# A change to a kernel

A Trainium2 kernel in Tile. Each change is traced through the code before it is run; then its result is given, and at the end why.

## The inputs

From the reference program:

~~~python
D_MODEL = 1024
BATCH = 1
SEQ = 1024
DEPTH = 1
MLSTM_HEADS = 4
MLSTM_WIDTH = D_MODEL
MLSTM_HEAD_DIM = MLSTM_WIDTH // MLSTM_HEADS
MLSTM_CHUNK = 128
CONV_WIDTH = 4
S5_WIDTH = D_MODEL // 2
S5_GROUP = 16
S5_GROUPS = S5_WIDTH // S5_GROUP
S5_STATE = 64
DT_MIN = 0.001
DT_MAX = 0.1
N_BRANCHES = 2
NORM_EPS = 1e-6
IN_TOTAL = 3 * MLSTM_WIDTH + 2 * MLSTM_HEADS + 2 * S5_WIDTH + N_BRANCHES * D_MODEL
kernel_name = "hybrid_mlstm_s5_gated_block"
_first_inputs = setup_inputs
_narrow_inputs = setup_inputs
~~~

The reference program's inputs, by name, type and shape:

~~~text
x: float32 [1, 1024, 1024]
norm_pre_g: float32 [1, 1024]
w_in: float32 [1, 1024, 6152]
conv_w: float32 [1, 4, 1024]
conv_b: float32 [1, 1024]
w_q: float32 [1, 4, 256, 256]
w_k: float32 [1, 4, 256, 256]
w_v: float32 [1, 4, 256, 256]
b_i: float32 [1, 4]
b_f: float32 [1, 4]
head_g: float32 [1, 1024]
skip_a: float32 [1, 1024]
w_a_out: float32 [1, 1024, 1024]
lam_re: float32 [1, 32, 64]
lam_im: float32 [1, 32, 64]
log_dt: float32 [1, 32]
B_re: float32 [1, 32, 64, 16]
B_im: float32 [1, 32, 64, 16]
C_re: float32 [1, 32, 16, 64]
C_im: float32 [1, 32, 16, 64]
D_skip: float32 [1, 32, 16]
w_glu: float32 [1, 512, 512]
b_glu: float32 [1, 512]
w_b_out: float32 [1, 512, 1024]
w_o: float32 [1, 1024, 1024]
norm_post_g: float32 [1, 1024]
~~~

## The kernel

This version passes the check below. Parts that the changes do not touch are left out, as marked.

~~~python
import math
from collections import deque
from contextlib import ExitStack
import concourse.bass as bass
import concourse.tile as tile
from concourse import mybir
from concourse._compat import with_exitstack
from concourse.masks import make_identity
F32 = mybir.dt.float32
F32R = mybir.dt.float32r
I32 = mybir.dt.int32
AF = mybir.ActivationFunctionType
ALU = mybir.AluOpType
PSUM = bass.MemoryType.PSUM
P = 128
L = 1024
D = 1024
KT = D // P
H = 4
DH = 256
NCH = 8
G = 32
GP = 16
NS = 64
NG = 16
TS = 8
DV = DH + 2
EPS = 1e-6
NEG = -1.0e30
OFF_U, OFF_Z, OFF_O, OFF_IF, OFF_UB, OFF_ZB, OFF_G = 0, 1024, 2048, 3072, 3080, 3592, 4104
@with_exitstack
def hybrid_block(ctx, tc, x, norm_pre_g, w_in, conv_w, conv_b, w_q, w_k, w_v, b_i, b_f, head_g,
# ... lines 33 to 36 left out
    V, A, PE, PL, SY = nc.vector, nc.scalar, nc.tensor, nc.gpsimd, nc.sync
    def sbpool(name, bufs=1):
        return tc.tile_pool(name=name, bufs=bufs, reuse_waits="tile")
    main = ctx.enter_context(sbpool("main"))
    wp = ctx.enter_context(sbpool("wp", 2))
    ps = ctx.enter_context(tc.tile_pool(name="ps", bufs=1, space=PSUM))
    def bank():
        return ps.tile([P, 512], F32, tag="pp", bufs=3, name="pp")
    def mbank():
        return ps.tile([P, 512], F32, tag="pm", bufs=5, name="pm")
    dscr = ctx.enter_context(tc.tile_pool(name="dscr", bufs=1, space=bass.MemoryType.DRAM))
    t1_d = dscr.tile([D, L], F32, name="t1_d")
    t2_d = dscr.tile([D, L], F32, name="t2_d")
    zb_d = dscr.tile([512, L], F32, name="zb_d")
    yg_d = dscr.tile([512, L], F32, name="yg_d")
    gb_d = dscr.tile([D, L], F32, name="gb_d")
    pa_d = dscr.tile([D, L], F32, name="pa_d")
    yh_d = dscr.tile([768, L], F32, name="yh_d")
    yl_d = dscr.tile([768, L], F32, name="yl_d")
    cs_d = dscr.tile([D, L], F32, name="cs_d")
    sz_d = dscr.tile([D, L], F32, name="sz_d")
    so_d = dscr.tile([L, D], F32, name="so_d")
    int_d = dscr.tile([32, P], F32, name="int_d")
    nm_d = dscr.tile([32, P], F32, name="nm_d")
    ident = main.tile([P, P], F32, name="ident")
    make_identity(nc, ident)
    halfm = main.tile([P, 8], F32, name="halfm")
    PL.memset(halfm, -0.5)
    pending = deque()
    def store(dst, src):
        pending.append(lambda: SY.dma_start(dst, src))
    stage2 = []
    early = []
    def defer(f, n=1):
        stage2.append([n, f])
    def step2():
        old = list(stage2)
        stage2.clear()
        for n, f in old:
            if n > 1:
                stage2.append([n - 1, f])
            else:
                f()
    def flush2():
        while stage2:
            step2()
    def tick():
        while pending:
            pending.popleft()()
    xh = [main.tile([P, L], F32R, tag=f"xh{k}", name=f"xh{k}") for k in range(KT)]
    xl = [main.tile([P, L], F32R, tag=f"xl{k}", name=f"xl{k}") for k in range(KT)]
    def dma_w(parts, kt, ncol):
        if ncol == 768:
            raws = []
            for c0, ps_ in ((0, parts[:2]), (512, parts[2:])):
                raw = wp.tile([P, kt, 256 * len(ps_)], F32, tag="wr", name="wr")
# ... lines 93 to 99 left out
        for k0 in range(0, kt, step):
            n = min(step, kt - k0)
            raw = wp.tile([P, n, ncol], F32, tag="wr", name="wr")
# ... lines 103 to 110 left out
    def split_w(kt, ncol, raws):
        wh = wp.tile([P, kt, ncol], F32R, tag="wh", name="wh")
        wl = wp.tile([P, kt, ncol], F32R, tag="wl", name="wl")
        for k0, n, raw, c0, w in raws:
            hi = wh[:, k0:k0 + n, c0:c0 + w]
            A.activation(hi, raw, AF.Copy)
            V.tensor_tensor(wl[:, k0:k0 + n, c0:c0 + w], raw, hi.bitcast(F32), op=ALU.subtract)
        return wh, wl
# ... lines 119 to 122 left out
    def plan(key, parts, kt, ncol):
        order.append((key, parts, kt, ncol))
    def fetch():
        if order and not raw_q:
            key, parts, kt, ncol = order.popleft()
            raw_q.append((key, kt, ncol, dma_w(parts, kt, ncol)))
    def pump():
        if not ready:
            fetch()
            if raw_q:
                key, kt, ncol, raws = raw_q.popleft()
                ready.append((key, split_w(kt, ncol, raws)))
        pending.append(fetch)
    def take(key, ahead=True):
        pump()
        k, w = ready.popleft()
        assert k == key, (k, key)
        if ahead:
            pump()
        return w
    def win_piece(off, n=256):
        return [w0[:, off:off + n]]
    def dot3(o, lh, ll, rh, rl, k, first, last):
        PE.matmul(o, lh, rh, start=first, stop=False)
        PE.matmul(o, lh, rl, start=False, stop=False)
        PE.matmul(o, ll, rh, start=False, stop=last)
    def proj_cm(o, w, mcol, rh, rl, sl, ks=None, first=True, last=True):
        wh, wl = w
        ks = list(range(len(rh))) if ks is None else ks
        for i, k in enumerate(ks):
            dot3(o, wh[:, i, mcol:mcol + P], wl[:, i, mcol:mcol + P], rh[k][:, sl], rl[k][:, sl], k,
                 first and i == 0, last and i == len(ks) - 1)
    def proj_tm(o, lhs_h, lhs_l, w, c0, n, nk):
        wh, wl = w
        for k in range(nk):
            dot3(o, lhs_h(k), lhs_l(k), wh[:, k, c0:c0 + n], wl[:, k, c0:c0 + n], k, k == 0,
                 k == nk - 1)
    HS = [slice(0, 512), slice(512, 1024)]
    fillers = deque()
    def run(u):
        tick()
        pre, body = u
        if pre:
            pre()
        if fillers and fillers[0][0]:
            fillers[0][0]()
            fillers[0] = (None,) + fillers[0][1:]
        while early:
            early.pop(0)()
        new = len(stage2)
        body()
        fresh = stage2[new:]
        del stage2[new:]
        step2()
        stage2.extend(fresh)
    def fill(n=1):
        for _ in range(n):
            if fillers:
                run(fillers.popleft())
    def unit(body, pre=None):
        return (pre, body)
    for i in range(1):
# ... lines 185 to 187 left out
    for i in range(1, 8):
        plan(("g", i), win_piece(OFF_G + 256 * i), KT, 256)
    for i in range(2):
        plan(("zb", i), win_piece(OFF_ZB + 256 * i), KT, 256)
    plan("glu", [w_glu[0]], 4, 512)
    for i in range(2):
        plan(("yb", i), [w_b_out[0][:, 512 * i:512 * i + 512]], 4, 512)
    for h in range(H):
        if h == 0:
            plan(("o", 0), [w0[:, OFF_O:OFF_O + 256], w0[:, OFF_IF:OFF_IF + 8]], KT, 264)
        else:
            plan(("o", h), win_piece(OFF_O + DH * h), KT, 256)
        plan(("u", h), win_piece(OFF_U + DH * h), KT, 256)
        plan(("z", h), win_piece(OFF_Z + DH * h), KT, 256)
        plan(("qkv", h), [w_q[0, h], w_k[0, h], w_v[0, h]], 2, 768)
    for i in range(4):
        plan(("ya", i), [w_a_out[0][0:768, 256 * i:256 * i + 256]], 6, 256)
    plan("ya3", [w_a_out[0][768:1024, :]], 2, 1024)
    for i in range(4):
        plan(("wo", i), [w_o[0][:, 256 * i:256 * i + 256]], KT, 256)
    pa = ExitStack()
    gp_ = pa.enter_context(sbpool("gp", 3))
    prep = ExitStack()
    xp = prep.enter_context(sbpool("xp", 8))
    ssx = xp.tile([P, NCH], F32, tag="ssx", bufs=1, name="ssx")
    def load_x(t):
        xt = xp.tile([P, D], F32, tag="xt", name="xt")
        SY.dma_start(xt, x[0, t * P:(t + 1) * P, :])
        return xt
    def norm_x(t, xt):
        s = ssx[:, t:t + 1]
        jk = xp.tile([P, D], F32, tag="junk", bufs=2, name="junk")
        A.activation(jk, xt, AF.Square, accum_out=s)
        PL.tensor_scalar(s, s, 1.0 / D, EPS, op0=ALU.mult, op1=ALU.add)
        PL.tensor_tensor(s, s, halfm[:, 0:1], op=ALU.pow)
        V.tensor_scalar(xt, xt, s, None, op0=ALU.mult)
    def evac_x(hf, k, pt):
        A.activation(xh[k][:, HS[hf]], pt, AF.Copy, scale=gpre[:, k:k + 1])
        V.scalar_tensor_tensor(xl[k][:, HS[hf]], pt, gpre[:, k:k + 1],
                               xh[k][:, HS[hf]].bitcast(F32), op0=ALU.mult, op1=ALU.subtract)
    def trans_x(hf, k, xts):
        pt = mbank()
        for t in range(4):
            PE.transpose(pt[:, t * P:(t + 1) * P], xts[t][:, k * P:(k + 1) * P], ident)
        evac_x(hf, k, pt)
    def spill_tanh(o, dst):
        t = gp_.tile([P, 512], F32, tag="tg", bufs=3, name="tg")
        A.activation(t, o, AF.Tanh, scale=0.5)
        store(dst, t)
    cur = {}
    def g_unit(i, m, hf):
        if m == 0 and hf == 0:
            cur["g"] = take(("g", i))
        o = bank()
        proj_cm(o, cur["g"], m * P, xh, xl, HS[hf])
        ct = 2 * i + m
        dst = (t1_d if ct < 8 else t2_d)[(ct % 8) * P:(ct % 8 + 1) * P, HS[hf]]
        spill_tanh(o, dst)
    def zb_unit(i, m, hf):
        if m == 0 and hf == 0:
            cur["zb"] = take(("zb", i))
        o = bank()
        proj_cm(o, cur["zb"], m * P, xh, xl, HS[hf])
        t = gp_.tile([P, 512], F32, tag="tg", bufs=3, name="tg")
        A.activation(t, o, AF.Tanh, scale=0.5)
        V.scalar_tensor_tensor(t, t, 1.0, o, op0=ALU.add, op1=ALU.mult)
        ct = 2 * i + m
        store(zb_d[ct * P:(ct + 1) * P, HS[hf]], t)
    xts = [load_x(t) for t in range(4)]
    NPAR = 68
    prow = xp.tile([NPAR, P], F32, tag="prow", bufs=1, name="prow")
    r0 = 0
    for src, n in ((norm_pre_g, 8), (conv_w, 32), (conv_b, 8), (head_g, 8), (skip_a, 8), (b_glu, 4)):
        src = src[0]
        src = src.rearrange("j (k p) -> (j k) p", p=P) if len(src.shape) == 2 else \
            src.rearrange("(k p) -> k p", p=P)
        SY.dma_start(prow[r0:r0 + n, :], src)
# ... lines 265 to 267 left out
    par = main.tile([P, NPAR], F32, name="par")
    gpre, cw, cb = par[:, 0:8], par[:, 8:40].rearrange("p (j k) -> p j k", j=4), par[:, 40:48]
    pts = [bank() if k < 3 else mbank() for k in range(KT)]
    for i in range(24):
        PE.transpose(pts[i % 4][:, :P], ident, ident)
    for t in range(4):
        norm_x(t, xts[t])
        for k in range(KT):
            PE.transpose(pts[k][:, t * P:(t + 1) * P], xts[t][:, k * P:(k + 1) * P], ident)
        if t == 2:
# ... lines 278 to 280 left out
    hg, sk, bgl = par[:, 48:56], par[:, 56:64], par[:, 64:68]
    for k in range(KT):
        evac_x(0, k, pts[k])
        if k == 1:
            pump()
    V.tensor_scalar(par[:, 48:64], par[:, 48:64], 0.25, None, op0=ALU.mult)
    V.tensor_scalar(bgl, bgl, 0.5, None, op0=ALU.mult)
    for t in range(4):
        norm_x(t + 4, xts2[t])
    run(unit(lambda: g_unit(0, 0, 0)))
    for k in range(4):
        trans_x(1, k, xts2)
    run(unit(lambda: g_unit(0, 1, 0)))
    for k in range(4, 8):
        trans_x(1, k, xts2)
    for m in range(2):
        run(unit(lambda: g_unit(0, m, 1)))
    prep.close()
    s5 = ExitStack()
    sp = s5.enter_context(sbpool("sp"))
    ut, u0s = {}, {}
    def b4k(name, shape, bufs=1, tag=None):
        return sp.tile(list(shape), F32, tag=tag or name, bufs=bufs, name=name)
    def ub_unit(pc, j):
        if j == 0:
            cur["ub"] = take(("ub", pc))
            for q in range(2):
                u0s[2 * pc + q] = b4k("u0", (P, 8, TS, NG), 4)
        o = bank()
        proj_tm(o[:, :256], lambda k: xh[k][:, j::TS], lambda k: xl[k][:, j::TS], cur["ub"], 0, 256,
                KT)
        for q in range(2):
            A.copy(u0s[2 * pc + q][:, :, j, :],
                   o[:, q * P:(q + 1) * P].rearrange("p (g m) -> p g m", m=NG))
    def ut_half(b, hb):
        if hb == 0:
            ut[b] = b4k("ut", (P, 8, P), 4)
        pt = mbank()
        for g in range(4):
            PE.transpose(pt[:, g * P:(g + 1) * P],
                         u0s[b][:, 4 * hb + g].rearrange("p j m -> p (j m)"), ident)
        A.copy(ut[b][:, 4 * hb:4 * hb + 4].rearrange("p g c -> p (g c)"), pt)
    ub_steps = deque((pc, j) for pc in range(2) for j in range(TS))
    def ubstep():
        if ub_steps:
            pc, j = ub_steps.popleft()
            run(unit(lambda: ub_unit(pc, j)))
            if pc and j % 2:
                ut_half(j // 4, j // 2 % 2)
    def small(name, shape=(P, GP)):
        return sp.tile(list(shape), F32, name=name, tag=name)
    prm = sp.tile([GP, 3, P], F32, name="prm", tag="w_i")
# ... lines 333 to 342 left out
    craw = sp.tile([P, 2, 2, P], F32, name="craw", tag="w_r")
# ... lines 344 to 352 left out
    for _ in range(4):
        ubstep()
    pt = mbank()
    for j in range(3):
        PE.transpose(pt[:, j * GP:(j + 1) * GP], prm[:, j, :], ident[:GP, :GP])
    lri = small("lri", (P, 3, GP))
    V.tensor_copy(lri.rearrange("p a b -> p (a b)"), pt[:, :3 * GP])
    lr, li, ld = lri[:, 0, :], lri[:, 1, :], lri[:, 2, :]
    pt = mbank()
    for j in range(2):
        for gh in range(2):
# ... lines 364 to 369 left out
    ubstep()
    def tt(o, a, b, op):
        V.tensor_tensor(o, a, b, op=op)
    def mul(o, a, b):
        tt(o, a, b, ALU.mult)
    magic = 12582912.0
    def pexp(o, a, n):
# ... lines 377 to 425 left out
    mul(tq, li, li)
    tt(den, den, tq, ALU.add)
    V.reciprocal(den, den)
    V.tensor_scalar(nr, a_r, -1.0, None, op0=ALU.add)
    mul(q_r, nr, lr)
    mul(tq, a_i, li)
    tt(q_r, q_r, tq, ALU.add)
    mul(q_r, q_r, den)
    mul(q_i, a_i, lr)
    mul(tq, nr, li)
    tt(q_i, q_i, tq, ALU.subtract)
    mul(q_i, q_i, den)
    ubstep()
    cm_t = [small("cm0", (P, GP * NG))]
    def cmul(o_r, o_i, xr, xi, yr, yi, t=None, t2=None):
# ... lines 441 to 448 left out
        mul(t, xi, yi)
        tt(o_r, o_r, t, ALU.subtract)
        t2 = t if t2 is None else t2
        mul(o_i, xr, yi)
        mul(t2, xi, yr)
        tt(o_i, o_i, t2, ALU.add)
    def bc(a, shape):
        return a.to_broadcast(shape)
# ... lines 457 to 480 left out
    for k in range(1, 10):
# ... lines 482 to 485 left out
        mul(tq, pi_, pi_)
        tt(nrm, nrm, tq, ALU.add)
        V.tensor_scalar(nrm, nrm, -0.5, 1.5, op0=ALU.mult, op1=ALU.add)
        mul(pr, pr, nrm)
# ... lines 490 to 492 left out
    eye2 = small("eye2", (32, NG))
    tt(eye2, ident[:32, 0:NG], ident[:32, NG:2 * NG], ALU.add)
    ddm = small("ddm", (32, GP, NG))
    mul(ddm, bc(dd.unsqueeze(2), [32, GP, NG]), bc(eye2.unsqueeze(1), [32, GP, NG]))
    for i in range(1, 8):
        for hf in range(2):
            for m in range(2):
                fillers.append(unit(lambda i=i, m=m, hf=hf: g_unit(i, m, hf)))
    for i in range(2):
        for hf in range(2):
            for m in range(2):
                fillers.append(unit(lambda i=i, m=m, hf=hf: zb_unit(i, m, hf)))
    st = {}
    fl = "p g c -> p (g c)"
    def s5_pre(b):
# ... lines 508 to 521 left out
        mul(tv, c_i, pi_)
        tt(v_r, v_r, tv, ALU.subtract)
        mul(v_n, c_n, pi_)
        mul(tv, c_i, pr_)
        tt(v_n, v_n, tv, ALU.subtract)
        ec_r, ec_i = b4k("ec_r", (P, 4, P)), b4k("ec_i", (P, 4, P))
        PL.memset(ec_r[:, :, 0:1], 1.0)
# ... lines 529 to 541 left out
    def s5_w(b):
        q = st[b]
        wt = b4k("wt", (P, 2, 4, P))
        for ri, w in enumerate(q["w"]):
            pt = mbank()
            for g in range(4):
                PE.transpose(pt[:, g * P:(g + 1) * P], w[:, g].rearrange("p s m -> p (s m)"), ident)
            A.copy(wt[:, ri].rearrange("p g c -> p (g c)"), pt)
        q["wt"] = wt
    def s5_k(b):
        q = st[b]
        v_r, v_n = q["v"]
        kp = mbank()
        for g in range(4):
            for ri, (bd, v) in enumerate(((bd_r, v_r), (bd_i, v_n))):
# ... lines 557 to 560 left out
        A.copy(kt_.rearrange("p g j n -> p (g j n)"), kp[:32, :])
        tt(kt_[:, :, 0, :], kt_[:, :, 0, :], ddm[:, 4 * b:4 * b + 4, :], ALU.add)
        m0 = q["m0"]
        PL.memset(m0, 0.0)
# ... lines 565 to 568 left out
    def s5_x(b):
        q = st[b]
        xr, xi = mbank(), mbank()
        for g in range(4):
            for b2 in range(2):
# ... lines 574 to 584 left out
        mul(zt2, xr, ei)
        tt(zr, zr, zt, ALU.add)
        tt(zi, zi, zt2, ALU.subtract)
        rf = q["rho"].rearrange(fl)
        V.tensor_tensor_scan(zr, rf, zr, 0.0, op0=ALU.mult, op1=ALU.add)
# ... lines 590 to 597 left out
        mul(t_a, zis, eis)
        tt(s_r[:, :, 1:], s_r[:, :, 1:], t_a, ALU.subtract)
        mul(s_i[:, :, 1:], zrs, eis)
        mul(t_b, zis, ers)
        tt(s_i[:, :, 1:], s_i[:, :, 1:], t_b, ALU.add)
        q["s"] = (s_r, s_i)
    def s5_y(b):
# ... lines 605 to 608 left out
        ysb = b4k("ysb", (P, TS, 8, NG), 4, "u0")
        yps = [mbank() for _ in range(2)]
        for g in range(4):
            for b2 in range(2):
# ... lines 613 to 624 left out
    def s5_out(b):
        ysb = st[b]["y"]
        yg = b4k("yg", (P, L), 4, "u0")
        for th_ in range(2):
            pt = mbank()
            for t in range(4):
                PE.transpose(pt[:, t * P:(t + 1) * P],
                             ysb[:, 4 * th_ + t].rearrange("p g n -> p (g n)"), ident)
            A.activation(yg.rearrange("p (c t) -> p t c", t=TS)[:, 4 * th_:4 * th_ + 4, :],
                         pt.rearrange("p (t c) -> p t c", t=4), AF.Gelu_apprx_tanh)
        store(yg_d[b * P:(b + 1) * P, :], yg)
    ubstep()
    s5_pre(0)
    while ub_steps:
        ubstep()
    fill(1)
    for j in range(2):
        ut_half(2, j)
    fill(1)
    for b in range(4):
        s5_w(b)
        s5_k(b)
        fill(1)
        if b == 0:
            for j in range(2):
                ut_half(3, j)
            fill(1)
        s5_x(b)
        if b < 3:
            s5_pre(b + 1)
        fill(3)
        s5_y(b)
        fill(2)
        s5_out(b)
        fill(1 if b else 0)
    s5.close()
    fill(2)
    tick()
    gl = ExitStack()
    gq = gl.enter_context(sbpool("gq"))
    yg, ygh, ygl = [], [], []
    for k in range(4):
        a = gq.tile([P, L], F32, name=f"yg{k}")
        SY.dma_start(a, yg_d[k * P:(k + 1) * P, :])
        hi = gq.tile([P, L], F32R, name=f"ygh{k}")
        lo = gq.tile([P, L], F32R, name=f"ygl{k}")
        A.activation(hi, a, AF.Copy)
        V.tensor_tensor(lo, a, hi.bitcast(F32), op=ALU.subtract)
        yg.append(a)
        ygh.append(hi)
        ygl.append(lo)
    ybh = [gq.tile([P, L], F32R, name=f"ybh{k}") for k in range(4)]
    ybl = [gq.tile([P, L], F32R, name=f"ybl{k}") for k in range(4)]
    aux = {}
    def load_aux(key, src):
        t = gq.tile([P, 512], F32, tag="aux", bufs=4, name="aux")
        SY.dma_start(t, src)
        aux[key] = t
    def glu_unit(m, hf):
        if m == 0 and hf == 0:
            cur["glu"] = take("glu")
        zt_ = aux.pop((0, m, hf))
        o = bank()
        proj_cm(o, cur["glu"], m * P, ygh, ygl, HS[hf])
        t = gp_.tile([P, 512], F32, tag="tg", bufs=3, name="tg")
        A.activation(t, o, AF.Tanh, scale=0.5, bias=bgl[:, m:m + 1])
        V.scalar_tensor_tensor(t, t, 1.0, yg[m][:, HS[hf]], op0=ALU.add, op1=ALU.mult)
        mul(t, t, zt_)
        A.activation(ybh[m][:, HS[hf]], t, AF.Copy)
        tt(ybl[m][:, HS[hf]], t, ybh[m][:, HS[hf]].bitcast(F32), ALU.subtract)
    def yb_unit(i, m, hf):
        if m == 0 and hf == 0:
            cur["yb"] = take(("yb", i))
        ct = 4 * i + m
        t2 = aux.pop((1, ct, hf))
        o = bank()
        proj_cm(o, cur["yb"], m * P, ybh, ybl, HS[hf])
        V.scalar_tensor_tensor(t2, t2, 1.0, o, op0=ALU.add, op1=ALU.mult)
        store(gb_d[ct * P:(ct + 1) * P, HS[hf]], t2)
    fill(2)
    tick()
    for hf in range(2):
        for m in range(4):
            fillers.append(unit(lambda m=m, hf=hf: glu_unit(m, hf),
                                lambda m=m, hf=hf: load_aux((0, m, hf), zb_d[m * P:(m + 1) * P, HS[hf]])))
    for i in range(2):
        for hf in range(2):
            for m in range(4):
                ct = 4 * i + m
                fillers.append(unit(lambda i=i, m=m, hf=hf: yb_unit(i, m, hf),
                                    lambda ct=ct, hf=hf: load_aux((1, ct, hf), t2_d[ct * P:(ct + 1) * P, HS[hf]])))
    while fillers:
        fill()
    tick()
    gl.close()
# ... lines 720 to 722 left out
    def ht(shape, name, bufs, dt_=F32):
        return hp.tile(list(shape), dt_, tag=name, bufs=bufs, name=name)
    def const(shape, name):
        return hp.tile(list(shape), F32, name=name, tag=name)
# ... lines 727 to 730 left out
    PL.memset(tri, 1.0)
    PL.affine_select(tri, tri, pattern=[[1, P]], compare_op=ALU.is_ge, fill=0.0, base=0,
                     channel_multiplier=-1)
    msk = const((P, P), "msk")
    PL.memset(msk, 0.0)
    PL.affine_select(msk, msk, pattern=[[1, P]], compare_op=ALU.is_ge, fill=NEG, base=0,
                     channel_multiplier=-1)
    onc = const((P, 1), "onc")
# ... lines 739 to 741 left out
    def o_unit(h, c):
        if c == 0:
            cur["o"] = take(("o", h), h == 0)
        n = 264 if h == 0 else 256
        o = bank()
        cs = slice(c * P, (c + 1) * P)
        proj_tm(o[:, :n], lambda k: xh[k][:, cs], lambda k: xl[k][:, cs], cur["o"], 0, n, KT)
        t = ht((P, DH), "sow", 2)
        A.activation(t, o[:, :DH], AF.Tanh, scale=0.5)
        store(so_d[cs, h * DH:(h + 1) * DH], t)
        if h == 0:
            tt(gall[:, :, c], o[:, 256:264], bif, ALU.add)
        if c == NCH - 1:
            cur["u"] = take(("u", h))
    aT = {}
    def gates_1():
# ... lines 758 to 773 left out
    def gates_2():
        lf, ig = aT["lf"], aT["ig"]
        pb = mbank()
        PE.matmul(pb[:, 0:32], tri, lf, start=True, stop=True)
        b_t, a_t = const((P, 32), "g_b"), const((P, 32), "g_a")
        A.copy(b_t, pb[:, 0:32])
        tt(a_t, ig, b_t, ALU.subtract)
        aT["a"], aT["b"] = a_t, b_t
    def gates_3():
        lf, a_t = aT["lf"], aT["a"]
        p2 = mbank()
        PE.transpose(p2[:32, :P], a_t, ident)
        cm = ht((32, P), "hr", 5)
        at_ = ht((32, P), "hr", 5)
        V.tensor_copy(at_, p2[:32, :P])
        V.tensor_tensor_scan(cm, at_, at_, NEG, op0=ALU.max, op1=ALU.max)
        aT["cm"] = cm
    def gates_4():
        lf, cm = aT["lf"], aT["cm"]
        p3 = mbank()
        PE.transpose(p3[:1, 0:32], cm[:, P - 1:P], ident[:32, :32])
        p4 = mbank()
        PE.matmul(p4[:1, 0:32], onc, lf, start=True, stop=True)
        rows = const((1, 3, 32), "g_rows")
# ... lines 798 to 805 left out
    def gates_5():
        rows, cm, b_t = aT["rows"], aT["cm"], aT["b"]
        p5 = mbank()
        PE.matmul(p5[:32, 0:1], rows[:, 2, :], onc[0:1, :], start=True, stop=True)
        mp = const((32, 1), "g_mp")
        V.tensor_copy(mp, p5[:32, 0:1])
        M = ht((32, P), "hr", 5)
# ... lines 813 to 820 left out
    def gates_6():
        M, b_t = aT["M"], aT["b"]
        p6 = mbank()
        PE.transpose(p6[:, 0:32], M, ident[:32, :32])
        eb = const((P, 32), "g_eb")
        tt(eb, p6[:, 0:32], b_t, ALU.add)
        A.activation(eb, eb, AF.Exp, scale=-1.0)
        aT["E"] = eb
    dts, its = {}, {}
    def decay_load(h, q):
        r0 = 8 * h + 4 * q
        d_ = ht((P, 4, P), "dec", 2)
        SY.dma_start(d_, nm_d[r0:r0 + 4, :].partition_broadcast(P))
        i_ = ht((P, 4, P), "int", 2)
        SY.dma_start(i_, int_d[r0:r0 + 4, :].partition_broadcast(P))
        dts[h, q], its[h, q] = d_, i_
    def decay(h, q):
        r0 = 8 * h + 4 * q
        d_ = dts[h, q]
        tt(d_, d_, bc(msk.unsqueeze(1), [P, 4, P]), ALU.add)
        for c in range(4):
            A.activation(d_[:, c, :], d_[:, c, :], AF.Exp, bias=aT["a"][:, r0 + c:r0 + c + 1])
    csk, szt, uhl, chl = {}, {}, {}, {}
    halo = {}
    def u_unit(h, m, hf):
        o = bank()
        proj_cm(o, cur["u"], m * P, xh, xl, HS[hf])
        ct = 2 * h + m
        hi, lo = ht((P, 512), "hlh", 5, F32R), ht((P, 512), "hll", 5, F32R)
        A.activation(hi, o, AF.Copy)
        tt(lo, o, hi.bitcast(F32), ALU.subtract)
        uhl[h, m, hf] = (hi, lo)
        acc = ht((P, 512), "t2k", 5)
        A.activation(acc, o, AF.Identity, scale=cw[:, 3, ct:ct + 1], bias=cb[:, ct:ct + 1])
        if hf == 0:
            hl_ = ht((P, 4), "halo", 4)
            V.tensor_copy(hl_[:, 0:3], o[:, 509:512])
            halo[h, m] = hl_
        for j in (2, 1, 0):
            s = 3 - j
            V.scalar_tensor_tensor(acc[:, s:], o[:, :512 - s], cw[:, j, ct:ct + 1], acc[:, s:],
                                   op0=ALU.mult, op1=ALU.add)
            if hf == 1:
                V.scalar_tensor_tensor(acc[:, :s], halo[h, m][:, 3 - s:3], cw[:, j, ct:ct + 1],
                                       acc[:, :s], op0=ALU.mult, op1=ALU.add)
        defer(lambda: u_act(h, m, hf, acc), 2 if h == 0 and m == 0 and hf else 1)
    def u_act(h, m, hf, acc):
        ct = 2 * h + m
        t = ht((P, 512), "t2k", 5)
        A.activation(t, acc, AF.Tanh, scale=0.5)
        V.scalar_tensor_tensor(acc, t, 1.0, acc, op0=ALU.add, op1=ALU.mult)
        hi, lo = ht((P, 512), "hlh", 5, F32R), ht((P, 512), "hll", 5, F32R)
        A.activation(hi, acc, AF.Copy)
        PL.tensor_tensor(lo, acc, hi.bitcast(F32), op=ALU.subtract)
        chl[h, m, hf] = (hi, lo)
        PL.tensor_scalar(t, acc, sk[:, ct:ct + 1], 0.0, op0=ALU.mult, op1=ALU.add)
        store(cs_d[ct * P:(ct + 1) * P, HS[hf]], t)
    def z_unit(h, m, hf):
        if m == 0 and hf == 0:
            cur["z"] = take(("z", h), False)
        o = bank()
        proj_cm(o, cur["z"], m * P, xh, xl, HS[hf])
        t = ht((P, 512), "t2k", 5)
        A.activation(t, o, AF.Tanh, scale=0.5)
        V.scalar_tensor_tensor(t, t, 1.0, o, op0=ALU.add, op1=ALU.mult)
        ct = 2 * h + m
        store(sz_d[ct * P:(ct + 1) * P, HS[hf]], t)
        if m and hf:
            pump()
    qt, kt, vt = {}, {}, {}
    def v_unit(h, hf):
        w = cur["qkv"]
        if hf == 0:
            pump()
        vh, vl = ht((P, 4, DV), "vh", 2, F32R), ht((P, 4, DV), "vl", 2, F32R)
        PL.memset(vh[:, :, DH:DH + 1].bitcast(F32), 1.0)
        PL.memset(vh[:, :, DH + 1:DV].bitcast(F32), 0.0)
        PL.memset(vl[:, :, DH:DV].bitcast(F32), 0.0)
        for c in range(0, 4, 2):
            o = mbank()
            for j in range(2):
                cs = slice((c + j) * P, (c + j + 1) * P)
                proj_tm(o[:, j * DH:(j + 1) * DH], lambda k: uhl[h, k, hf][0][:, cs],
                        lambda k: uhl[h, k, hf][1][:, cs], w, 2 * DH, DH, 2)
            o = o.rearrange("p (c d) -> p c d", c=2)
            A.activation(vh[:, c:c + 2, :DH], o, AF.Copy)
            tt(vl[:, c:c + 2, :DH], o, vh[:, c:c + 2, :DH].bitcast(F32), ALU.subtract)
        vt[h, hf] = (vh, vl)
    def qk_unit(h, hf, which):
        if hf == 0 and which == 0:
            cur["qkv"] = take(("qkv", h), False)
        w = cur["qkv"]
        r = ht((P, 2, 512), "qk"[which], 1)
        for m in range(2):
            o = bank()
            proj_cm(o, w, which * DH + m * P, [chl[h, k, hf][0] for k in range(2)],
                    [chl[h, k, hf][1] for k in range(2)], slice(0, 512))
            A.activation(r[:, m, :], o, AF.Copy, scale=0.5 if which == 0 else 0.5 / 16.0)
        (qt if which == 0 else kt)[h, hf] = r
        if which and hf:
            pump()
    hst = {}
    def load_so(h, c):
        t = ht((P, DH), "so", 3)
        SY.dma_start(t, so_d[c * P:(c + 1) * P, h * DH:(h + 1) * DH])
        so[h, c] = t
    def load_cz(h, hf):
        for m in range(2):
            ct = 2 * h + m
            for dst, src in ((csk, cs_d), (szt, sz_d)):
                t = ht((P, 512), "cz", 4)
                SY.dma_start(t, src[ct * P:(ct + 1) * P, HS[hf]])
                dst[h, m, hf] = t
    def attn_a(h, c):
        hf, cl = c // 4, c % 4
        sl = slice(cl * P, (cl + 1) * P)
        q_, k_ = qt[h, hf], kt[h, hf]
        d_, i_ = dts[h, hf], its[h, hf]
        sc = mbank()
        for m in range(2):
            PE.matmul(sc[:, :P], k_[:, m, sl], q_[:, m, sl], start=m == 0, stop=m == 1)
        s_, sh, sl_ = ht((P, P), "sT", 1), ht((P, P), "sTh", 2, F32R), ht((P, P), "sTl", 2, F32R)
        mul(s_, sc[:, :P], d_[:, cl, :])
        qh = ql = ksh = ksl = None
        if c > 0:
            q2 = ht((P, 2, P), "q2", 1)
            qh, ql = ht((P, 2, P), "q2h", 2, F32R), ht((P, 2, P), "q2l", 2, F32R)
            mul(q2, q_[:, :, sl], bc(i_[:, cl, :].unsqueeze(1), [P, 2, P]))
        A.activation(sh, s_, AF.Copy)
        if c < NCH - 1:
            pt = mbank()
            for m in range(2):
                PE.transpose(pt[:, m * P:(m + 1) * P], k_[:, m, sl], ident)
            ksh, ksl = ht((P, DH), "ksh", 2, F32R), ht((P, DH), "ksl", 2, F32R)
            A.activation(ksh, pt[:, :DH], AF.Copy, scale=d_[:, cl, P - 1:P])
        if c > 0:
            A.activation(qh, q2, AF.Copy)
        tt(sl_, s_, sh.bitcast(F32), ALU.subtract)
        if c < NCH - 1:
            V.scalar_tensor_tensor(ksl, pt[:, :DH], d_[:, cl, P - 1:P], ksh.bitcast(F32),
                                   op0=ALU.mult, op1=ALU.subtract)
        if c > 0:
            tt(ql, q2, qh.bitcast(F32), ALU.subtract)
        hst[h, c] = (sh, sl_, qh, ql, ksh, ksl)
    ctm = {}
    def attn_b(h, c):
        hf, cl = c // 4, c % 4
# ... lines 968 to 973 left out
        if c < NCH - 1:
            for m in range(2):
                pc = mbank()
                ms = slice(m * P, (m + 1) * P)
                dot3(pc[:, :DV], ksh[:, ms], ksl[:, ms], vh, vl, 0, True, True)
                if c == 0:
                    A.copy(cf[:, m, :], pc[:, :DV])
                else:
                    V.scalar_tensor_tensor(cf[:, m, :], cf[:, m, :], its[h, hf][:, cl, P - 1:P],
                                           pc[:, :DV], op0=ALU.mult, op1=ALU.add)
        o = mbank()
        dot3(o[:, :DV], sh, sl_, vh, vl, 0, True, c == 0)
        if c > 0:
# ... lines 987 to 997 left out
        V.tensor_scalar(rd[:, cl:cl + 1], o[:, DH:DH + 1], -1.0, aT["E"][:, r:r + 1], op0=ALU.mult,
                        op1=ALU.max)
        tt(rd[:, cl:cl + 1], o[:, DH:DH + 1], rd[:, cl:cl + 1], ALU.max)
        V.reciprocal(rd[:, cl:cl + 1], rd[:, cl:cl + 1])
        hr = ht((P, DH), "hr", 5)
# ... lines 1003 to 1006 left out
        if c < NCH - 1:
            tt(cl_, cf, ch_.bitcast(F32), ALU.subtract)
            ctm["hl"] = (ch_, cl_)
        defer(lambda: attn_ss(c, sg, hr, hrs, rd, ss))
    def attn_ss(c, sg, hr, hrs, rd, ss):
        cl = c % 4
        A.activation(sg, hr, AF.Square, scale=rd[:, cl:cl + 1], accum_out=ss[:, cl:cl + 1])
        if cl == 3:
            PL.tensor_scalar(ss, ss, 0.25 / DH, EPS, op0=ALU.mult, op1=ALU.add)
            PL.tensor_tensor(ss, ss, halfm[:, 0:4], op=ALU.pow)
            PL.tensor_tensor(ss, ss, rd, op=ALU.mult)
            early.append(lambda: attn_c(hrs, ss))
    yh, yl = {}, {}
    def attn_c(hrs, ss):
        for c in range(4):
            V.tensor_scalar(hrs[c], hrs[c], ss[:, c:c + 1], None, op0=ALU.mult)
        hst["n"] = hrs
    def attn_d(h, hf):
        hrs = hst.pop("n")
        ts_ = []
        for m in range(2):
            ct = 2 * h + m
            pt = mbank()
            for c in range(4):
                PE.transpose(pt[:, c * P:(c + 1) * P], hrs[c][:, m * P:(m + 1) * P], ident)
            t = ht((P, 512), "t2k", 5)
            V.scalar_tensor_tensor(t, pt, hg[:, ct:ct + 1], csk.pop((h, m, hf)), op0=ALU.mult,
                                   op1=ALU.add)
            mul(t, t, szt.pop((h, m, hf)))
            ts_.append(t)
        defer(lambda: attn_e(h, hf, ts_))
    def attn_e(h, hf, ts_):
        outs = []
        for m in range(2):
            ct = 2 * h + m
            if h < H - 1:
                outs.append((ht((P, 512), "t2k", 5, F32R), ts_[m].bitcast(F32R)))
            else:
                outs.append((yh[ct][:, HS[hf]], yl[ct][:, HS[hf]]))
            A.activation(outs[m][0], ts_[m], AF.Copy)
        for m in range(2):
            ct = 2 * h + m
            hi, lo = outs[m]
            PL.tensor_tensor(lo, ts_[m], hi.bitcast(F32), op=ALU.subtract)
            if h < H - 1:
                store(yh_d[ct * P:(ct + 1) * P, HS[hf]], hi.bitcast(F32))
                store(yl_d[ct * P:(ct + 1) * P, HS[hf]], lo.bitcast(F32))
    ysteps = deque()
    def alloc_y(hf):
        for k in range(KT):
            yh[k], yl[k] = xh[k], xl[k]
        ysteps.extend((k, hf) for k in range(6))
    def ystep(n):
        for _ in range(min(n, len(ysteps))):
            k, hf = ysteps.popleft()
            SY.dma_start(yh[k][:, HS[hf]].bitcast(F32), yh_d[k * P:(k + 1) * P, HS[hf]])
            SY.dma_start(yl[k][:, HS[hf]].bitcast(F32), yl_d[k * P:(k + 1) * P, HS[hf]])
    yaux = {}
    def ya_pre(ct, hf, pool=None):
        rs = slice(ct * P, (ct + 1) * P)
        pool, a, b, n = (hp, "hlh", "hll", 5) if pool is None else (pool, "ft", "fpa", 5)
        t1 = pool.tile([P, 512], F32, tag=a, bufs=n, name="y_t1")
        SY.dma_start(t1, t1_d[rs, HS[hf]])
        gb = pool.tile([P, 512], F32, tag=b, bufs=n, name="y_gb")
        SY.dma_start(gb, gb_d[rs, HS[hf]])
        yaux[ct, hf] = (t1, gb)
    def ya_unit(i, m, hf):
        if m == 0 and hf == 0:
            cur["ya"] = take(("ya", i), i > 0)
        ct = 2 * i + m
        rs = slice(ct * P, (ct + 1) * P)
        t1, gb = yaux.pop((ct, hf))
        o = bank()
        proj_cm(o, cur["ya"], m * P, yh, yl, HS[hf], ks=list(range(6)))
        V.scalar_tensor_tensor(t1, t1, 1.0, o, op0=ALU.add, op1=ALU.mult)
        V.scalar_tensor_tensor(gb, gb, 0.25, t1, op0=ALU.mult, op1=ALU.add)
        store(pa_d[rs, HS[hf]], gb)
    def proj_units(h):
        us = []
        for hf in range(2):
            for m in range(2):
                us.append(lambda m=m, hf=hf: u_unit(h, m, hf))
        os_ = [lambda c=c: o_unit(h, c) for c in range(NCH)]
        zs = [lambda m=m, hf=hf: z_unit(h, m, hf) for hf in range(2) for m in range(2)]
        return us, os_, zs
    def qkv_units(h):
        r = []
        for hf in range(2):
            r.append(lambda hf=hf: v_unit(h, hf))
            r.append(lambda hf=hf: qk_unit(h, hf, 0))
            r.append(lambda hf=hf: qk_unit(h, hf, 1))
        return r
    us, os_, zs = proj_units(0)
    qs = qkv_units(0)
    for f in os_:
        run(unit(f))
    gates_1()
    mix = [us[0], zs[0], us[1], zs[1], zs[2], zs[3], us[2], qs[1], qs[2], us[3], qs[0], qs[3]]
    gates = {1: gates_2, 2: gates_3, 3: gates_4, 4: gates_5, 5: gates_6, 10: lambda: decay(0, 0)}
    seq = [(f, gates.get(i)) for i, f in enumerate(mix)]
    for f, g in seq:
        run(unit(f))
        if g:
            g()
        if g is gates_6:
            decay_load(0, 0)
            decay_load(0, 1)
    for h in range(H):
        qk1 = [unit(f) for f in qs[4:]]
        if h < H - 1:
            us, os_, zs = proj_units(h + 1)
            qs = qkv_units(h + 1)
            late = [qs[1], us[2], qs[2], us[3], qs[0], qs[3]]
            mix = os_ + [us[0], zs[0], us[1], zs[1], zs[2], zs[3]]
            fillers.extend(unit(f) for f in mix)
            for f in reversed(qk1):
                fillers.insert(6, f)
        else:
            alloc_y(1)
            late = []
            for i in range(3):
                for hf in range(2):
                    for m in range(2):
                        fillers.append(unit(lambda i=i, m=m, hf=hf: ya_unit(i, m, hf),
                                            lambda ct=2 * i + m, hf=hf: ya_pre(ct, hf)))
            for f in reversed(qk1):
                fillers.insert(4, f)
        load_so(h, 0)
        load_so(h, 1)
        if h == H - 1:
            for i in range(2):
                fillers[i][0]()
                fillers[i] = (None,) + fillers[i][1:]
        ystep(3)
        fill(1)
        attn_a(h, 0)
        for c in range(NCH):
            if c == 1 or c == 6:
                load_cz(h, c // 4)
            if c == 6 and h == H - 2:
                alloc_y(0)
            fill()
            ystep(3)
            if c < NCH - 1:
                attn_a(h, c + 1)
            if c == 5:
                attn_d(h, 0)
            attn_b(h, c)
            if c < NCH - 2:
                load_so(h, c + 2)
            if c % 4 == 3 and h < H - 1:
                decay_load(h + 1, c // 4)
            if c == 5 and h < H - 1:
                decay(h + 1, 0)
            if c == 1:
                decay(h, 1)
            if c == 2:
                fill(2)
            elif c % 4 != 3 if h < H - 1 else c == 4:
                fill()
        if h == H - 1:
            fill(2)
            attn_d(h, 1)
        for i, f in enumerate(late):
            run(unit(f))
            if i == 2:
                attn_d(h, 1)
        while fillers:
            fill()
        tick()
    flush2()
    hb_.close()
    fp = ctx.enter_context(sbpool("fp"))
    gpo = fp.tile([P, D], F32, name="gpo")
    SY.dma_start(gpo, norm_post_g[0].partition_broadcast(P))
    mh, ml = {}, {}
    maux = {}
    def mg_pre(ct, hf):
        rs = slice(ct * P, (ct + 1) * P)
        t1 = fp.tile([P, 512], F32, tag="ft", bufs=5, name="ft")
        SY.dma_start(t1, t1_d[rs, HS[hf]])
        pr = fp.tile([P, 512], F32, tag="fpa", bufs=5, name="fpa")
        SY.dma_start(pr, pa_d[rs, HS[hf]])
        maux[ct, hf] = (t1, pr)
    def mg_unit(ct, hf):
        if ct == 0 and hf == 0:
            cur["ya3"] = take("ya3", False)
        t1, pr = maux.pop((ct, hf))
        o = bank()
        proj_cm(o, cur["ya3"], ct * P, yh, yl, HS[hf], ks=[6, 7])
        V.scalar_tensor_tensor(t1, t1, 1.0, o, op0=ALU.add, op1=ALU.mult)
        tt(t1, t1, pr, ALU.add)
        mh[ct, hf] = fp.tile([P, 512], F32R, name=f"mh{ct}{hf}")
        ml[ct, hf] = fp.tile([P, 512], F32R, name=f"ml{ct}{hf}")
        A.activation(mh[ct, hf], t1, AF.Copy)
        defer(lambda: tt(ml[ct, hf], t1, mh[ct, hf].bitcast(F32), ALU.subtract))
    ob, xres = {}, {}
    sso = fp.tile([P, NCH, 4], F32, name="sso")
    def wo_unit(i, t):
        if t == 0:
            cur["wo"] = take(("wo", i), i > 0)
        if i == 0:
            ob[t] = main.tile([P, D], F32, tag=f"xh{t}", name=f"ob{t}")
            xres[t] = main.tile([P, D], F32, tag=f"xl{t}", name=f"xr{t}")
        if i == 1:
            SY.dma_start(xres[t], x[0, t * P:(t + 1) * P, :])
        hf = t // 4
        sl = slice((t % 4) * P, (t % 4 + 1) * P)
        o = bank()
        proj_tm(o[:, :256], lambda k: mh[k, hf][:, sl], lambda k: ml[k, hf][:, sl], cur["wo"], 0, 256,
                KT)
        cs = slice(256 * i, 256 * (i + 1))
        jk = fp.tile([P, 256], F32, tag="fjk", bufs=2, name="fjk")
        A.activation(jk, o[:, :256], AF.Square, accum_out=sso[:, t, i:i + 1])
        mul(ob[t][:, cs], o[:, :256], gpo[:, cs])
        if i == 3:
            s = fp.tile([P, 1], F32, tag="fs", bufs=4, name="fs")
            V.tensor_reduce(s, sso[:, t, :], axis=mybir.AxisListType.X, op=ALU.add)
            PL.tensor_scalar(s, s, 1.0 / D, 4.0 * EPS, op0=ALU.mult, op1=ALU.add)
            PL.tensor_tensor(s, s, halfm[:, 0:1], op=ALU.pow)
            for q in range(2):
                qs_ = slice(512 * q, 512 * q + 512)
                V.scalar_tensor_tensor(ob[t][:, qs_], ob[t][:, qs_], s, xres[t][:, qs_],
                                       op0=ALU.mult, op1=ALU.add)
                store(out[0, t * P:(t + 1) * P, qs_], ob[t][:, qs_])
    def mgf(ct, hf):
        fillers.append(unit(lambda: mg_unit(ct, hf), lambda: mg_pre(ct, hf)))
    def yaf(m, hf):
        fillers.append(unit(lambda: ya_unit(3, m, hf), lambda: ya_pre(6 + m, hf, fp)))
    yaf(0, 0)
    mgf(0, 0)
    yaf(1, 0)
    mgf(1, 0)
    mgf(2, 0)
    yaf(0, 1)
    mgf(3, 0)
    mgf(4, 0)
    yaf(1, 1)
    for ct in range(5, KT):
        mgf(ct, 0)
    for ct in range(KT):
        mgf(ct, 1)
    fill(9)
    pump()
    fill(5)
    for t in range(4):
        run(unit(lambda: wo_unit(0, t)))
        fill(2)
    pump()
    for t in range(4, 8):
        run(unit(lambda: wo_unit(0, t)))
    for i in range(1, 4):
        for t in range(NCH):
            run(unit(lambda: wo_unit(i, t)))
    tick()
_INS = ["x", "norm_pre_g", "w_in", "conv_w", "conv_b", "w_q", "w_k", "w_v", "b_i", "b_f", "head_g",
        "skip_a", "w_a_out", "lam_re", "lam_im", "log_dt", "B_re", "B_im", "C_re", "C_im", "D_skip",
        "w_glu", "b_glu", "w_b_out", "w_o", "norm_post_g"]
_OUTS = [((1, 1024, 1024), "float32")]
def kernel(**inputs):
    import numpy as _np
    import concourse.bacc as _bacc
    import concourse.tile as _tile
    from concourse import mybir as _mybir
    from concourse.bass_utils import run_bass_kernel_spmd as _run
    nc = _bacc.Bacc("TRN2", target_bir_lowering=False, num_devices=1)
    arrays, args = {}, []
    for name in _INS:
        a = _np.ascontiguousarray(inputs[name])
        arrays[f"in_{name}_dram"] = a
        args.append(nc.dram_tensor(f"in_{name}_dram", a.shape, _mybir.dt.from_np(a.dtype),
                                   kind="ExternalInput").ap())
    for i, (shape, dtype) in enumerate(_OUTS):
        d = _mybir.dt.from_np(_np.dtype(dtype))
        args.append(nc.dram_tensor(f"out_{i}_dram", shape, d, kind="ExternalOutput").ap())
    with _tile.TileContext(nc) as tc:
        hybrid_block(tc, *args)
    r = _run(nc, [arrays], core_ids=[0])
    return r.results[0]["out_0_dram"]
~~~

## The check

Each version is built for the chip and then run in the instruction-level simulator with its race detector on. The run must end, and the outputs must be finite and agree with the reference within bounds. A version can fail by a data race, a semaphore race, a deadlock, NaN or inf, wrong values, a read of memory that it has not written, or a refusal by the build. The simulator fills memory that was never written with NaN and refuses most reads of bytes that still belong to an earlier tile. Tile gives a tile its slot at its first write; tiles of one tag take their slots in the order in which the code first writes them, while other ready work may be reordered; a deadlock over slots is found when the kernel is built. The race detector takes semaphore waits and drains, with what follows from them, as order. Queue order serves between TensorE's matmuls and transposes, except in the row-tile case below; on another engine it does not order a compute instruction's write after an earlier compute instruction's read, whatever the distance. It also counts as data races, when nothing orders them, two engines on one PSUM bank and 32-partition quadrant, reads included; two matmuls from different row tiles of one tiling mode into one bank and quadrant; and two Pool instructions in which different Q7 cores both read or both write the same 16 partitions, the cores being counted from each operand's start partition. A wait on an engine's compute instruction covers its earlier compute instructions. Most reads of SBUF or PSUM bytes last written under another tensor's name are refused, padding included.

## Change 1, to the kernel above

~~~diff
--- before.py
+++ after.py
@@ -897,7 +897,7 @@
         PL.memset(vh[:, :, DH + 1:DV].bitcast(F32), 0.0)
         PL.memset(vl[:, :, DH:DV].bitcast(F32), 0.0)
         for c in range(0, 4, 2):
-            o = mbank()
+            o = bank() if hf else mbank()
             for j in range(2):
                 cs = slice((c + j) * P, (c + j + 1) * P)
                 proj_tm(o[:, j * DH:(j + 1) * DH], lambda k: uhl[h, k, hf][0][:, cs],
@@ -1122,7 +1122,6 @@
             for f in reversed(qk1):
                 fillers.insert(6, f)
         else:
-            alloc_y(1)
             late = []
             for i in range(3):
                 for hf in range(2):
@@ -1130,15 +1129,15 @@
                         fillers.append(unit(lambda i=i, m=m, hf=hf: ya_unit(i, m, hf),
                                             lambda ct=2 * i + m, hf=hf: ya_pre(ct, hf)))
             for f in reversed(qk1):
-                fillers.insert(4, f)
+                fillers.insert(3, f)
         load_so(h, 0)
         load_so(h, 1)
         if h == H - 1:
             for i in range(2):
                 fillers[i][0]()
                 fillers[i] = (None,) + fillers[i][1:]
-        ystep(3)
-        fill(1)
+        if h < H - 1:
+            fill()
         attn_a(h, 0)
         for c in range(NCH):
             if c == 1 or c == 6:
@@ -1162,7 +1161,7 @@
                 decay(h, 1)
             if c == 2:
                 fill(2)
-            elif c % 4 != 3 if h < H - 1 else c == 4:
+            elif c % 4 != 3 if h < H - 1 else c in (4, 6):
                 fill()
         if h == H - 1:
             fill(2)
@@ -1171,6 +1170,9 @@
             run(unit(f))
             if i == 2:
                 attn_d(h, 1)
+            if i == 4 and h == H - 2:
+                alloc_y(1)
+                ystep(6)
         while fillers:
             fill()
         tick()
@@ -1199,12 +1201,12 @@
         mh[ct, hf] = fp.tile([P, 512], F32R, name=f"mh{ct}{hf}")
         ml[ct, hf] = fp.tile([P, 512], F32R, name=f"ml{ct}{hf}")
         A.activation(mh[ct, hf], t1, AF.Copy)
-        defer(lambda: tt(ml[ct, hf], t1, mh[ct, hf].bitcast(F32), ALU.subtract))
+        defer(lambda: PL.tensor_tensor(ml[ct, hf], t1, mh[ct, hf].bitcast(F32), op=ALU.subtract))
     ob, xres = {}, {}
     sso = fp.tile([P, NCH, 4], F32, name="sso")
     def wo_unit(i, t):
         if t == 0:
-            cur["wo"] = take(("wo", i), i > 0)
+            cur["wo", i] = take(("wo", i), i > 1)
         if i == 0:
             ob[t] = main.tile([P, D], F32, tag=f"xh{t}", name=f"ob{t}")
             xres[t] = main.tile([P, D], F32, tag=f"xl{t}", name=f"xr{t}")
@@ -1213,7 +1215,7 @@
         hf = t // 4
         sl = slice((t % 4) * P, (t % 4 + 1) * P)
         o = bank()
-        proj_tm(o[:, :256], lambda k: mh[k, hf][:, sl], lambda k: ml[k, hf][:, sl], cur["wo"], 0, 256,
+        proj_tm(o[:, :256], lambda k: mh[k, hf][:, sl], lambda k: ml[k, hf][:, sl], cur["wo", i], 0, 256,
                 KT)
         cs = slice(256 * i, 256 * (i + 1))
         jk = fp.tile([P, 256], F32, tag="fjk", bufs=2, name="fjk")
@@ -1233,29 +1235,27 @@
         fillers.append(unit(lambda: mg_unit(ct, hf), lambda: mg_pre(ct, hf)))
     def yaf(m, hf):
         fillers.append(unit(lambda: ya_unit(3, m, hf), lambda: ya_pre(6 + m, hf, fp)))
-    yaf(0, 0)
-    mgf(0, 0)
-    yaf(1, 0)
-    mgf(1, 0)
-    mgf(2, 0)
-    yaf(0, 1)
-    mgf(3, 0)
-    mgf(4, 0)
-    yaf(1, 1)
-    for ct in range(5, KT):
-        mgf(ct, 0)
-    for ct in range(KT):
-        mgf(ct, 1)
-    fill(9)
+    todo = deque((ct, hf) for hf in range(2) for ct in range(KT))
+    for m, hf in ((0, 0), (1, 0), (0, 1), (1, 1)):
+        yaf(m, hf)
+        mgf(*todo.popleft())
+        mgf(*todo.popleft())
+    for ct, hf in todo:
+        mgf(ct, hf)
+    fill(10)
     pump()
-    fill(5)
+    fill(3)
     for t in range(4):
         run(unit(lambda: wo_unit(0, t)))
         fill(2)
     pump()
+    run(unit(lambda: wo_unit(1, 0)))
     for t in range(4, 8):
         run(unit(lambda: wo_unit(0, t)))
-    for i in range(1, 4):
+    pump()
+    for t in range(1, 8):
+        run(unit(lambda: wo_unit(1, t)))
+    for i in range(2, 4):
         for t in range(NCH):
             run(unit(lambda: wo_unit(i, t)))
     tick()
~~~

### Trace

1. The diff, in order.
 - `v_unit`: for hf=1 the PSUM tile comes from tag `pp` (3 bufs) instead of `pm` (5 bufs).
 - Head 3: `alloc_y(1)` is removed, and the q/k units are inserted at 3, not 4.
 - Before `attn_a(h, 0)`: `ystep(3)` goes, and the single fill runs only for h<3.
 - Loop of head 3: extra fills at c in (4, 6), previously only c=4.
 - Late list of head 2: after i=4, `alloc_y(1)` and `ystep(6)`.
 - `mg_unit`: the deferred `ml` subtract moves from Vector to Pool.
 - `wo_unit`: `cur["wo", i]`, look-ahead only for i>1.
 - Tail: new order of `yaf`/`mgf`, fills 10 and 3, `wo_unit(1, 0)` ahead of `wo_unit(0, 4..7)`, one more `pump`.

2. `v_unit` bank. The tile is [P, 512] F32, one bank, and holds two 256-column groups. The loop `for j in range(2)` finishes group 0 before group 1 starts. The Trainium skill (PSUM page) says the first flag clears written-bits, not data, so group 0 survives. Do Scalar and Vector read the bank together? The `tt` into `vl` reads `vh`, written by the activation on `o`, so it follows that read. Each `pp` tile is evacuated within its own unit, so three slots rotate without a later unit being needed.

3. Early loading of half 1. `yh[k], yl[k] = xh[k], xl[k]`, so `ystep` overwrites xh/xl columns 512..1023. Who still reads them at late i=4 of head 2? Fillers for h=2 number 8+6+2=16. Fills: 1 before the loop, 8 in it, 2 extra at c=2, and 5 extra at c=0,1,4,5,6: 16. So all o and z units for head 3 are already emitted. The late list is qs[1], us[2], qs[2], us[3], qs[0], qs[3]. The readers us[2] and us[3] are entries 1 and 3. Entry 5 is `v_unit(3, 1)`, which reads `uhl`, not xh. No xh reader of half 1 under the old contents is left.

4. Are `yh_d`/`yl_d` rows for k=4,5, half 1 written first? `attn_ss(7)` runs in step2 of entry 0, and `attn_c` goes through `early` at entry 1. `attn_d(2, 1)` follows entry 2 and defers `attn_e`, which runs in step2 of entry 3 and appends the stores. Entry 4 begins with `tick()`, which issues them. Then `ystep(6)` reads rows 0..5. Heads 0 and 1 stored theirs long before. Queue position alone would not order the DMAs, but the stores come first in the code, so the loads carry a dependence on them.

5. Is `ysteps` clean? `alloc_y(0)` at c=6 adds six, and c=6 and c=7 take three each. At c=6, 14 units have run (through zs[1]), so half 0 of xh is free, as in the older arrangement. `ystep(6)` then takes exactly the six of half 1. In head 3 `ystep(3)` sees an empty deque and does nothing. The half-1 `ya_unit` calls thus find all six k loaded.

6. Head 3 filler order: ya(0,0), ya(1,0), ya(0,1), qk0, qk1, ya(1,1), then eight more; 14 in total. Counts: c=0 gives 1, c=1 gives 2, c=2 gives 3 then 5, c=3 gives 6, c=4 gives 8, c=5 gives 9, c=6 gives 11, c=7 gives 12. Tags `q` and `k` have one buffer. Is the half-1 tile written before the half-0 tile's last reader? `attn_a(3, 3)` is emitted in trip c=2 before `fill(2)`, which runs indices 3 and 4. `attn_a(3, 4)` in trip c=3 needs the new tiles and finds them.

7. Does `attn_d(3, 1)` find `hst["n"]`? Two fillers remain at `fill(2)`: the first run puts `attn_c` in `early`, the second calls it. One extra fill at c=6 replaces the one dropped before the loop, so the total still fits exactly. For `attn_d(3, 0)`: trip c=4 runs two units, the first for `attn_ss`, the second for `attn_c`. It is ready at c=5.

8. `hlh`/`hll` (5 bufs) at head 3. The first two fillers have a pre function, so `fillers[i][0]()` is callable. Live in `hlh`: chl of half 1 (2) plus two prefetched `y_t1`, 4 in all. At run 1 the third prefetch comes when the first `y_t1` has its last use behind it: again 4. `y_gb` of unit 0 is stored by the tick of run 1, before the prefetch. In run 4 the prefetch of ya(1,1) adds one to the two chl tiles. Five slots suffice.

9. Weights in head 3. `v_unit(3, 0)` pumps ya0 into the slot of u3, last read in late entry 3. `qk_unit(3, 1, 1)` pumps ya1 after its matmuls, into the qkv slot. ya1's take at index 6 pumps ya2 into ya0's slot, and ya0's fourth unit is index 5. That closes.

10. Tail order. Indices: 0 ya, 1–2 mg(0,1), 3 ya, 4–5 mg(2,3), 6 ya, 7–8 mg(4,5), 9 ya, 10–11 mg(6,7) of half 0, 12–19 mg(0..7) of half 1. `pa_d` for ct 6 and 7 half 0 is produced at 0 and 3; the reads are prefetched in runs 9 and 10, after the ticks. Half 1: producers at 6 and 9, consumers at 18 and 19. These hold.

11. Weight slots in the tail. ("ya",3) and "ya3" occupy both `wh` slots. `fill(10)` ends with index 9, the last user of ("ya",3), then `pump()` splits wo0 into that slot. wo1 is split after the t<4 loop; does mg still need "ya3"? Indices 13..19 are seven units and four `fill(2)` cover them. wo1 is taken by `wo_unit(1, 0)`. wo2 is split after `wo_unit(0, 7)`, the last user of wo0. wo3 is split in take(wo2), after wo1's seventh remaining unit. The key assertion sees wo0, wo1, wo2, wo3 in plan order.

12. Are the `ml` tiles written before use, given the deferral? ml[7,0] is deferred by index 11 and emitted in step2 of index 12, the last unit of `fill(3)`; `wo_unit(0, 0)` comes next. ml[7,1] is deferred by index 19. The next run is `wo_unit(1, 0)`, whose body reads only half 0, and its step2 emits ml[7,1]. `wo_unit(0, 4)` follows. Both margins are exact, yet both close.

13. Pool subtract: all operands are SBUF F32/F32R on 128 partitions, the same form `u_act` uses for `lo`. Every core touches its own partitions. `t1` in tag `ft` (5 bufs) is taken in the run of the filler before its own and last read in the run right after its own.

14. `wo_unit(1, 0)` early: `ob[0]` and `xres[0]` exist from `wo_unit(0, 0)`. The xres load takes the slot of xl0, last read at index 9. ob[6] and ob[7] reuse xh6/xh7, read by mg up to index 19, and are first written after it. The keyed `cur["wo", 0]` keeps wo0 valid while wo1 is in use.

15. The left-out part of `attn_b` is not altered by the diff, and its place relative to `attn_a` and `attn_d` is kept. No fault was found. The riskiest new access is the early overwrite of xh/xl half 1 by `ystep(6)`; the line closing it is `late = [qs[1], us[2], qs[2], us[3], qs[0], qs[3]]`, with both readers and the store tick before i=4 ends. The forecast is that the version passes.

Verdict before the run: it passes the check (chance of passing: 90 in 100).

### Result

The version passed the check.

## Why change 1 passed

A near version read memory that it had not written, or went out of bounds:

~~~text
RuntimeError: Attempt to read data for sbuf tensor ml70_9225 (id: 1160) accessed memory that's potentially conflicting with
  - k_8394 (line 724, id: 1024)
~~~

From that version to this one:

~~~diff
--- before.py
+++ after.py
@@ -1245,5 +1245,5 @@
     fill(10)
     pump()
-    fill(2)
+    fill(3)
     for t in range(4):
         run(unit(lambda: wo_unit(0, t)))
~~~

The tightest place is the hand-over from `mg_unit` to `wo_unit`. `mg_unit` only defers the write of `ml[ct, hf]`. `run` calls `body()` first and `step2()` after it, so that write is emitted after the next unit's body.

`wo_unit(0, 0)` reads `ml[k, 0]` for all eight k. `fill(10)` covers indices 0 to 9. `fill(3)` covers 10, 11 and 12, which are mg(6,0), mg(7,0) and mg(0,1). The run of index 12 emits `ml[7, 0]`, just before `wo_unit(0, 0)`.

With the near version's `fill(2)`, index 11 is last. The body of `wo_unit(0, 0)` then reads `ml70` before its subtract has been emitted. The message names that tile, and memory that may still belong to tile `k` of the closed pool. Tile orders a read only behind writes already in the code, so no wait could help. The rule comes from `run` in the code, and the message confirms it.

For half 1, index 19 is the last filler. `run(unit(lambda: wo_unit(1, 0)))` reads only half 0 and emits `ml[7, 1]` before `wo_unit(0, 4)` reads it.

On a chip. No chip run of this version is shown, and a pass in the simulator leaves that open.

The trace in hindsight. The forecast was right. Step 12 decided it: it placed `ml[7, 0]` in step2 of index 12 and called the margin exact, and the near version's failure with one filler fewer bears that out. Recounted: 16 fillers in head 2, 14 in head 3, 20 in the tail; all agree. Step 15 ranked the half-1 `ystep(6)` as riskiest. That access is sound, but the near run shows the `ml` margin to be one unit wide. The pass settles for the simulator the early xh/xl overwrite, the `hlh` slots and the weight order. Step 15 rests in part on the left-out lines of `attn_b`, which the diff does not touch.

To carry over. When a software-pipelined kernel moves units or changes fill counts, and a tile's write is deferred until after the next unit's body, count the units between the producer and the first reader. At least one other unit, or a flush such as `flush2()`, must run between them.
